# A change to a kernel

A Trainium2 kernel in raw Bass. Each change is traced through the code before it is run; then its result is given, and at the end why.

## The inputs

From the reference program:

~~~python
D_MODEL = 1024
BATCH = 1
SEQ = 512
DEPTH = 1
D_MIX = D_MODEL
N_GROUPS = 4
GROUP = D_MIX // N_GROUPS
HEAD_DIM = 64
LRU_BLOCKS = GROUP // HEAD_DIM
LRU_BLOCK_DIM = GROUP // LRU_BLOCKS
LRU_CONV = 4
LRU_C = 8.0
SC_CONV = 3
FOX_HEADS = GROUP // HEAD_DIM
NSA_HEADS = GROUP // HEAD_DIM
CMP_LEN = 32
CMP_STRIDE = 16
CMP_HIDDEN = 128
SLC_BLOCK = 64
SLC_TOPK = 16
WINDOW = 512
Q_BLOCK = 128
REL_BUCKETS = 32
REL_MAX_DIST = 128
D_FF = ((8 * D_MODEL // 3 + 255) // 256) * 256
NEG_INF = -1e30
BIG = 1e30
RMS_EPS = 1e-6
C_LRU_X = 0
C_LRU_G = C_LRU_X + GROUP
C_SC_B = C_LRU_G + GROUP
C_SC_C = C_SC_B + GROUP
C_SC_X = C_SC_C + GROUP
C_FOX_Q = C_SC_X + GROUP
C_FOX_K = C_FOX_Q + GROUP
C_FOX_V = C_FOX_K + GROUP
C_FOX_F = C_FOX_V + GROUP
C_NSA_Q = C_FOX_F + FOX_HEADS
C_NSA_KV = C_NSA_Q + GROUP
C_NSA_G = C_NSA_KV + 6 * HEAD_DIM
N_IN = C_NSA_G + 3 * NSA_HEADS
DEPTH_2 = 4
N_MIXERS = 3
GRID_W = 64
EPS = 1e-6
CONV_WIDTH = 31
NAT_HEADS = 16
NAT_MAX_KH = 8
NAT_KW = 16
def setup_inputs(seed=0):
    out = dict(first_inputs(seed))
    for name, value in second_inputs(seed + 1).items():
        if name != "x":
            out[name + "_2"] = value
    return out
def setup_inputs(seed=0):
    import zlib
    import numpy as np
    out = dict(_drawn_inputs(seed))
    spreads = {}
    factors = {'lru_b_gates': 8.0,
     'fox_f_bias': 27.944,
     'fox_qk_norm': 4.907,
     'nsa_qk_norm': 5.835,
     'nsa_gate_bias': 8.0,
     'norm_ffn': 3.622,
     'norm1_g_2': 2.846,
     'conv_b_in_2': 3.824,
     'conv_ln_g_2': 3.867,
     'conv_ln_b_2': 3.996,
     'nat_q_norm_g_2': 8.0,
     'nat_k_norm_g_2': 8.0,
     'nat_rpb_2': 50.414,
     'ret_gn_g_2': 26.617,
     'norm2_g_2': 5.169,
     'conv_dw_b_2': 3.264,
     'ffn_dw_b_2': 5.319}
    for name, (base, spread) in spreads.items():
        noise = np.random.default_rng([zlib.crc32(name.encode()), seed]).standard_normal(out[name].shape)
        drawn = base * np.exp(spread * noise) if base else spread * noise
        out[name] = __import__('jax').numpy.asarray(drawn.astype(out[name].dtype))
    for name, factor in factors.items():
        out[name] = (out[name] * factor).astype(out[name].dtype)
    return out
~~~

## The kernel

This version passes the check below. Parts that the changes do not touch are left out, as marked.

~~~python
import itertools
import math
from collections import deque
from contextlib import ExitStack
import numpy as np
import concourse.bass as bass
from concourse import mybir
T = 512
D = 1024
DC = 8
FFC = 22
EPS = 1e-6
NEG = -1.0e30
ML = 896
FF_PARTS = ((0, 8), (8, 15), (15, 22))
NRAW = 4
NSPLIT = 3
# ... lines 18 to 22 left out
WIDE = 4
# ... lines 24 to 26 left out
PARAMS = (
# ... lines 28 to 35 left out
    out, at = {}, 0
# ... lines 37 to 40 left out
POFF, NPRM = offsets(PARAMS)
COFF, NCST = offsets(CONSTS)
def linears():
# ... lines 44 to 49 left out
    for layer in range(4):
# ... lines 51 to 56 left out
        else:
            for name, n in (("in0", 12), ("in1", 12), ("in2", 12), ("out0", 8), ("in3", 12), ("out1", 8)):
                out.append((f"ret_{name}", 8, n))
# ... lines 60 to 65 stand in the diff
        return (0, 4, False), (4, 8, True), (8, mc, False)
    return (0, wide(name), True), (wide(name), mc, False)
N_TILES = sum(k * m for _, k, m in linears())
N_BLOCKS = (N_TILES + 7) // 8
class Ring:
    def __init__(self, aps, free=()):
        self.spare = deque((ap, free) for ap in aps)
    def get(self):
        return Slot(self, *self.spare.popleft())
class Slot:
    def __init__(self, ring, ap, free):
        self.ring, self.ap, self.free = ring, ap, free
    def done(self, *events):
        self.ring.spare.append((self.ap, events))
class Waits:
    def __init__(self, e):
        self.e, self.passed = e, {}
    def wait_ge(self, sem, value):
        if self.passed.get(id(sem), 0) < value:
            self.passed[id(sem)] = value
            self.e.wait_ge(sem, value)
class Count:
    def wait_ge(self, *a):
        return self
    def then_inc(self, *a):
        return self
# ... lines 92 to 96 left out
def build(nc, wst, xin, prm, cst, gatew, cmpw1, cmpw2, relm, natb, rope, dist, out):
# ... lines 98 to 101 left out
    MUL, ADD, SUB, MAX, MIN = ALU.mult, ALU.add, ALU.subtract, ALU.max, ALU.min
    AX = mybir.AxisListType.X
    with ExitStack() as ctx:
        def sb(name, shape, dt=f32):
            return ctx.enter_context(nc.sbuf_tensor(name, shape, dt))
        def sem(name):
            return ctx.enter_context(nc.semaphore(name))
        X = sb("X", [128, 8, T])
# ... lines 110 to 113 left out
        RAW = sb("RAW", [128, NRAW, 1024])
        WH = sb("WH", [128, NSPLIT, 1024], f32r)
        WL = sb("WL", [128, NSPLIT, 1024], f32r)
        PT = sb("PT", [128, 2, 4, T])
        BI = sb("BI", [128, 4, ML])
        PRM = sb("PRM", [128, NPRM])
        CST = sb("CST", [128, NCST])
        TT = sb("TT", [128, NTILE, T])
# ... lines 122 to 127 left out
        G8 = sb("G8", [128, 8])
        GT = sb("GT", [128, 4, 12])
        PSB = [ctx.enter_context(nc.psum_tensor(f"PS{i}", [128, T], f32)) for i in range(8)]
        raw_in = [sem(f"raw_in{i}") for i in range(NRAW)]
        x_in = [sem(f"x_in{k}") for k in range(8)]
        prm_in, prm2_in, cst_in, cst2_in = sem("prm_in"), sem("prm2_in"), sem("cst_in"), sem("cst2_in")
        gw_in, w1_in, w2_in, swap_in = sem("gw_in"), sem("w1_in"), sem("w2_in"), sem("swap_in")
        bias_in = [sem(f"bias_in{i}") for i in range(4)]
        hi_made, lo_made = sem("hi_made"), sem("lo_made")
        dve_made, act_made, pool_made, pe_made = sem("dve_made"), sem("act_made"), sem("pool_made"), sem("pe_made")
        out_stored = sem("out_stored")
        counted, value = {}, {}
        def did(s, *events, by=1):
            n = counted.get(id(s), 0) + by
            counted[id(s)] = n
            for event in events:
                value[event] = (s, n)
            return s, by
        def at(event):
            return value.get(event, (None, 0)) if counted["dry"] else value[event]
# ... lines 148 to 151 left out
        ident, ones, bones = cc("ident", 128), cc("ones", 128), cc("bones", 128)
        mask = cc("mask", ML)
# ... lines 154 to 160 left out
        n1 = POFF["norm1"]
# ... lines 162 to 171 left out
        def walk(steps):
            ids = itertools.count()
            def step(name, *args):
                i = next(ids)
                if name in steps:
                    steps[name](i, *args)
                return i
            tiles = Ring([TT[:, i, :] for i in range(NTILE)])
            pads = Ring([PD[:, i, :] for i in range(NPAD)])
            banks = Ring([p[:, :] for p in PSB])
            state = {"tile": 0, "loaded": 0, "split": 0, "small": 0, "beat": 0}
# ... lines 183 to 185 left out
            def small(n=1):
# ... lines 187 to 189 left out
                state["small"] += n
                return SM[:, a:a + n]
            def load_block():
                if state["loaded"] < N_BLOCKS:
                    step("load_block", state["loaded"])
                    state["loaded"] += 1
            def split_block():
                step("split_block", state["split"])
                state["split"] += 1
                load_block()
# ... lines 200 to 214 stand in the diff
            load_block()
            load_block()
            fetch(W2[:, :], cmpw2, w2_in, "w2")
            fetch(CST[:, 384:NCST], cst[:, 384:NCST], cst2_in, "cst2")
            for _ in range(NRAW - 3):
                load_block()
            for h in range(4):
                fetch(BI[:, h, :], relm[h, :, :], bias_in[h], ("rel_in", h))
            fetch(GW[:, :], gatew, gw_in, "gw")
            fetch(PRM[:, n1:NPRM], prm[:, n1:NPRM], prm2_in, "prm2")
# ... lines 225 to 238 left out
            def flush_ready():
                for queue in (soon, bg):
                    if queue and queue[0][0] <= state["tile"]:
                        queue.popleft()[1]()
                        return
            def mac(bank, mv, k, kc):
                b, j, closes = take_tile()
                h, l, made = mv[k]
                ends = k == kc - 1
                group = ("group", state["tile"])
# ... lines 249 to 257 stand in the diff
                        flush()
                    for bank in group:
                        done = mac(bank, mv, k, kc)
                        if k == kc - 1:
                            ended.append(done)
                        flush_ready()
# ... lines 264 to 282 stand in the diff
                    while (bg or soon) and len(tiles.spare) < ROOM:
                        next_step()
                    evac(m, bank, done)
            def by_tokens(mv, evac):
                group = [banks.get() for _ in range(4)]
                for k, (h, l, made) in enumerate(mv):
                    four = [take_tile() for _ in range(4)]
                    b, j = four[0][0:2]
                    ends = k == len(mv) - 1
                    for t, bank in enumerate(group):
# ... lines 293 to 299 left out
            def split_to(k, src, made, buf=None):
# ... lines 301 to 306 left out
            def norm_chunk(n, k, *x_made, first=False):
# ... lines 308 to 317 left out
            def norm_stats(n):
                n["rs"] = tiles.get()
                n["rs_made"] = rsqrt_of(n["rs"], n["sq"], n["sum"], ones, D)
# ... lines 321 to 328 left out
            def add_x(bank, m, *made):
                i = step("add_x", m, bank.ap, made)
                bank.done((i, "x"))
                return (i, "x")
# ... lines 333 to 354 left out
            def to_tokens(buf, made, dst):
# ... lines 356 to 364 left out
            def attend(units, every, beside={}):
# ... lines 366 to 369 left out
                def scores(n):
                    x = units[n]
                    W = x["W"]
# ... lines 373 to 387 left out
                def turn(n):
                    ss, sp, made = flight[n]
                    W = units[n]["W"]
# ... lines 391 to 427 left out
                at0 = max(state["tile"] + 4, state["beat"])
                for n in range(len(units) + 3):
                    bg.append((at0 + every * n, beat(n)))
                state["beat"] = at0 + every * (len(units) + 3)
            step("set_eps")
# ... lines 433 to 439 stand in the diff
            step("gain", G8[:, 1:2], pcol("nsa_qk"), 0.125, "g8b", ())
            n_mix = norm
            mixed = [None] * 8
            def out_norm(g, bufs, made):
# ... lines 444 to 446 left out
                def go():
                    r = tiles.get()
                    q = rsqrt_of(r, acc, (i, "sum"), ones, 256)
# ... lines 450 to 483 left out
            def lru_gate(c, bank, made):
# ... lines 485 to 494 left out
                def end():
# ... lines 496 to 591 left out
            def nsa_kv(j, bank, made):
                b = tiles.get()
                z = scaled(b.ap, bank, n_mix, made, b.free)
                if j == 0:
# ... lines 596 to 605 left out
                    def product(l0):
                        def f():
                            if l0 == 0:
                                st["cb"] = banks.get()
# ... lines 610 to 614 left out
                            j = step("cmp_gelu", hid.ap, hid.free, bk.ap, (i, "mm"))
                            bk.done((j, "f"))
                            st["hid"] = (hid, (j, "f"))
                            for s in blk:
                                s.done((i, "mm"))
                            for k in range(8):
                                fetch(X[:, k, :], xin[k, :, :], x_in[k], ("x_back", k), (i, "mm"))
                        return f
                    def go():
                        hid, h_made = st["hid"]
                        b0, ht, b1, b2 = banks.get(), tiles.get(), banks.get(), banks.get()
                        sq, r = tiles.get(), tiles.get()
                        i = step("cmp_kv", hid.ap, h_made, b0.ap, b0.free, ht.ap, ht.free, b1.ap, b1.free,
# ... lines 628 to 658 left out
            def nsa_q(c, bank, made):
# ... lines 660 to 707 left out
                for u in (3, 2, 1, 0):
                    for br in range(2):
                        units.append(dict(
                            q=b.ap, k=[kb.ap, other.ap] if br == 0 else [other.ap, kb.ap], made=(qt, kt, swapped), u=u,
                            W=128 * (u + 1), extra=None, bias=[causal(BI[:, 2 * c + p, :], u) for p in range(2)],
# ... lines 713 to 721 left out
            def mix_evac(m, bank, made):
                f, arg = MIX[m]
# ... lines 724 to 730 stand in the diff
                    x_made = add_x(bank, m, made, *((("x_back", m),) if x_back else ()))
                    if nxt is not None:
                        norm_chunk(nxt, m, x_made)
                return evac
            def ffn(norm, nxt, layer, final=False):
# ... lines 736 to 749 left out
                def conv(m, bank, made, off):
# ... lines 751 to 762 left out
                    else:
# ... lines 764 to 766 left out
                        hid[m // 2] = split_to(m // 2, b.ap, (j, "m"), b)
                fn = plain if layer is None else conv
                for n, (a, b) in enumerate(FF_PARTS):
                    hid.clear()
                    linear(norm["mv"], 2 * (b - a), lambda m, bank, made: fn(m, bank, made, a),
# ... lines 772 to 795 stand in the diff
                diag = Ring([PT[:, i, j, :] for i in range(2) for j in range(4)], (*pt_free[0], *pt_free[1]))
                flat = BI[:, :, :].rearrange("p a b -> p (a b)")
                stage = Ring([flat[:, T * i:T * i + T] for i in range(7)], bias_free)
# ... lines 799 to 848 left out
                def evac(m, bank, made):
# ... lines 850 to 884 left out
                cur["dg"] = diagonals(0)
                linear(norm["mv"], 16, evac, mid=lambda: norm_stats(norm), pace=1)
# ... lines 887 to 892 stand in the diff
                for k, (o, made) in enumerate(outs):
                    i = step("center", o.ap, cur["d"].ap, (made, cur["mean"]))
                    s = tiles.get()
                    j = step("square", s.ap, o.ap, ((i, "o"), *s.free))
                    j = step("add_up", k, var.ap, var.free, s.ap, (j, "sq"))
# ... lines 898 to 903 stand in the diff
                    y = banks.get()
                    ys.spare.append((y.ap, y.free))
                mv = []
                scales = [step("ln_scale", outs[0][0].ap, var.ap, (rs, "rs"))]
                for k, (o, _) in enumerate(outs):
# ... lines 909 to 913 left out
                    o.done((i, "silu"))
                    y.done((i, "lo"))
# ... lines 916 to 922 stand in the diff
                cur = {}
                slot_free = [bias_free] * 4
                turned = Ring([PT[:, i, j, :] for i in range(2) for j in range(4)], (*pt_free[0], *pt_free[1]))
                def evac(m, bank, made):
# ... lines 927 to 1009 left out
                        later(beat(n), 4 + 3 * n)
                linear(norm["mv"], 24, evac, mid=lambda: norm_stats(norm), pace=1)
# ... lines 1012 to 1018 stand in the diff
                fetch(sinv, rope[1, :, :], bias_in[2], "sin", *bias_free)
                fetch(dv, dist, bias_in[3], "dist", *bias_free)
                mvs = [None] * 8
                dm_free = [bias_free]
                rt = G8[:, 4:8]
                def start():
                    norm_stats(norm)
                    st["rope"] = step("rope_scale", norm["rs"].ap, norm["rs_made"])
                    def turn():
                        bank = banks.get()
# ... lines 1029 to 1033 left out
                def head(h):
# ... lines 1035 to 1124 left out
                    linear(norm["mv"], 4, gate, pace=1)
# ... lines 1126 to 1128 left out
                    return cur
                for h in range(4):
                    p_made = head(h)["p"]
# ... lines 1132 to 1138 stand in the diff
                if layer in (0, 3):
                    bias_free = conv_layer(norm, n2, layer // 3, bias_free)
                elif layer == 1:
# ... lines 1142 to 1146 left out
            assert state["tile"] == N_TILES and not bg and not soon
        def tensor(e):
            w = Waits(e)
            def mac(i, o, after, first, last, b, j, h, l, events):
# ... lines 1151 to 1162 stand in the diff
                for event in after:
                    w.wait_ge(*at(event))
                w.wait_ge(*at(("lo", b)))
# ... lines 1166 to 1168 left out
                if events:
                    t.then_inc(*did(pe_made, *events))
            def rsqrt(i, rs, rs_free, acc, made, mat, n, bank, bank_free):
# ... lines 1172 to 1175 left out
                e.matmul(bank, mat, acc, start=True, stop=True).then_inc(*did(pe_made, (i, "mm")))
            def turn4(src, bank, n, event):
                for b in range(n):
                    t = e.transpose(bank[:, 128 * b:128 * b + 128], src[:, 128 * b:128 * b + 128], ident)
                t.then_inc(*did(pe_made, event))
            def to_tokens(i, src, n, made, dst, dst_free, bank, bank_free):
# ... lines 1182 to 1186 left out
            def pair_scores(i, q, k, made, u, W, extra, pair, pair_free, sp, s_free, bias, bias_made, mx, nm, sm):
                for event in (*pair_free, *made):
                    w.wait_ge(*at(event))
                for p in range(2):
                    t = e.matmul(pair[p][:, 0:W], half(q, p)[:, 128 * u:128 * u + 128], half(k[p], p)[:, 0:W],
                                 start=True, stop=extra is None)
                    if extra is None:
                        t.then_inc(*did(pe_made, (i, "sc", p)))
# ... lines 1195 to 1200 left out
            def pair_turn(i, sp, n, made, tp, bank_free, parts, slot_free):
# ... lines 1202 to 1204 left out
                for p in range(2):
# ... lines 1206 to 1210 left out
                    t.then_inc(*did(pe_made, (i, "tr", p)))
            def pair_values(i, o, u, v, pp, start, stop, after):
# ... lines 1213 to 1218 left out
                t.then_inc(*did(pe_made, (i, "pv")))
            def nat_scores(i, q, k, qk_made, u, pair, pair_free, s, s_free, bias, h, mx, nm, sm):
# ... lines 1221 to 1223 left out
                for p in range(2):
                    e.matmul(pair[p][:, 0:NKEY], half(q, p)[:, 128 * u:128 * u + 128], half(k, p)[:, a:a + NKEY],
                             start=True, stop=True).then_inc(*did(pe_made, (i, "sc", p)))
# ... lines 1227 to 1231 left out
            def nat_values(i, o, u, v, slot, after):
# ... lines 1233 to 1238 left out
                t.then_inc(*did(pe_made, (i, "pv")))
# ... lines 1240 to 1253 left out
            def cmp_product(i, l0, bk, bk_free, blk, made):
# ... lines 1255 to 1262 left out
                t.then_inc(*did(pe_made, (i, "mm")))
            def cmp_kv(i, hid, made, b0, b0_free, ht, ht_free, b1, b1_free, b2, b2_free, sq, sq_free):
# ... lines 1265 to 1267 left out
                e.transpose(b0[:, 0:64], hid[0:64, 0:128], ident[0:64, 0:64]).then_inc(*did(pe_made, (i, "tr")))
# ... lines 1269 to 1276 left out
            def cmp_norm(i, sq, made, bk, bk_free, r, r_free):
# ... lines 1278 to 1280 left out
                e.matmul(bk[:, 0:31], bones, sq[:, 0:31], start=True, stop=True).then_inc(*did(pe_made, (i, "mm")))
            def cmp_scores(i, c, q, made, sc, sc_free, b0, b0_free, b1, b1_free, mx):
                for event in (*made, *b0_free, *b1_free):
                    w.wait_ge(*at(event))
                for p, bk in enumerate((b0, b1)):
# ... lines 1286 to 1288 left out
                    t.then_inc(*did(pe_made, (i, "m", p)))
            def cmp_turn(i, sc, made, bks, pcs):
                pr = by31(sc[:, 0:256], 8)
                for p, (bk, bk_free) in enumerate(bks):
# ... lines 1293 to 1297 left out
                    t.then_inc(*did(pe_made, (i, "tr") if p else (i, "tr", 0)))
            def cmp_values(i, o, pc, after):
                for event in after:
                    w.wait_ge(*at(event))
                e.matmul(o, VC[0:31, 0:64], pc[0:31, 0:T], start=False, stop=True).then_inc(*did(pe_made, (i, "mm")))
            def pe_taps(i, dgs, dg_made, pad, u_made, bk, bk_free, event):
# ... lines 1304 to 1309 left out
                t.then_inc(*did(pe_made, event))
            def add_up(i, k, d, d_free, o, o_made):
# ... lines 1312 to 1315 left out
                e.matmul(d, ones, o, start=k == 0, stop=k == 7).then_inc(*did(pe_made, (i, "mm")))
# ... lines 1317 to 1322 left out
            def rs_tokens(i, rs, rs_made, rt, bank, bank_free):
# ... lines 1324 to 1327 left out
            def ret_values(i, u, v, made, pt, bank, bank_free, s6, mv, rs):
# ... lines 1329 to 1332 left out
                t.then_inc(*did(pe_made, (i, "mm")))
            def ret_out(i, c, os, made, bank, bank_free, g, g_made, gain):
                for event in bank_free:
                    w.wait_ge(*at(event))
                w.wait_ge(*at(made))
                for u in range(4):
# ... lines 1339 to 1345 stand in the diff
                ret_values=ret_values, ret_out=ret_out))
        def scalar(e):
            w = Waits(e)
            table = [None]
            LNEXP = "natural_log_exp_and_others"
            def ln_exp():
# ... lines 1352 to 1361 stand in the diff
                e.activation(HH[:, k, :], src, ACT.Copy).then_inc(*did(act_made, (i, "hi")))
            def norm_chunk(i, k, gain, x_made, first, s, s_free, sq, total):
                for event in x_made:
                    w.wait_ge(*at(event))
                x = X[:, k, :]
                if first:
                    e.activation(XH[:, k, :], x, ACT.Copy, scale=gain).then_inc(*did(act_made, (i, "hi")))
# ... lines 1369 to 1371 left out
            def rsqrt(i, rs, rs_free, acc, made, mat, n, bank, bank_free):
# ... lines 1373 to 1376 left out
                w.wait_ge(*at((i, "mm")))
# ... lines 1378 to 1380 left out
            def square(i, s, src, after):
                for event in after:
                    w.wait_ge(*at(event))
                e.activation(s, src, ACT.Square).then_inc(*did(act_made, (i, "sq")))
# ... lines 1385 to 1393 left out
            def to_tokens(i, src, n, made, dst, dst_free, bank, bank_free):
# ... lines 1395 to 1397 left out
                e.activation(dst[:, 0:128 * n], bank[:, 0:128 * n], ACT.Copy).then_inc(*did(act_made, (i, "tok")))
            def pair_scores(i, q, k, made, u, W, extra, pair, pair_free, sp, s_free, bias, bias_made, mx, nm, sm):
# ... lines 1400 to 1404 left out
            def pair_turn(i, sp, n, made, tp, bank_free, parts, slot_free):
                for event in slot_free:
                    w.wait_ge(*at(event))
                for m, (slot, bank) in enumerate(parts):
                    w.wait_ge(*at((i, "tr", m if len(parts) == 2 else 1)))
                    e.activation(slot, bank, ACT.Copy).then_inc(*did(act_made, (i, "pt", m)))
# ... lines 1411 to 1417 left out
            def nat_turn(i, s, made, slot, slot_free, bank, bank_free):
# ... lines 1419 to 1421 left out
                e.activation(slot, bank, ACT.Copy).then_inc(*did(act_made, (i, "pt")))
            def sigmoid(i, o, src, bias, after):
# ... lines 1424 to 1426 left out
                e.activation(o, src, ACT.Sigmoid, scale=1.0, bias=bias).then_inc(*did(act_made, (i, "sig")))
# ... lines 1428 to 1499 left out
            def cmp_norm(i, sq, made, bk, bk_free, r, r_free):
# ... lines 1501 to 1503 left out
                w.wait_ge(*at((i, "mm")))
# ... lines 1505 to 1513 left out
            def cmp_turn(i, sc, made, bks, pcs):
                for p in range(2):
# ... lines 1516 to 1518 left out
                    e.activation(pcs[p][0][0:31, 0:T], bks[p][0][0:31, :], ACT.Copy).then_inc(
# ... lines 1520 to 1526 left out
            def pool_tap(i, s, after, src, gain, po, first, po_made):
                for event in after:
                    w.wait_ge(*at(event))
                e.activation(s, src, ACT.Copy, scale=gain).then_inc(*did(act_made, (i, "t")))
# ... lines 1531 to 1538 left out
            def ln_out(i, k, o, made, y, y_free, gain, bias):
# ... lines 1540 to 1545 left out
                e.activation(HH[:, k, :], y, ACT.Copy).then_inc(*did(act_made, (i, "hi")))
# ... lines 1547 to 1551 left out
            def decay(i, nl, lg, lg_made, free):
                ln_exp()
                w.wait_ge(*at((i, "min")))
                e.activation(dm, dm, ACT.Exp).then_inc(*did(act_made, (i, "dm")))
            def to_values(i, v, bank, rt, after):
                for event in after:
                    w.wait_ge(*at(event))
                e.activation(v, bank, ACT.Copy, scale=rt).then_inc(*did(act_made, (i, "v")))
            def ret_values(i, u, v, made, pt, bank, bank_free, s6, mv, rs):
                ln_exp()
                w.wait_ge(*at((i, "stats")))
# ... lines 1563 to 1570 stand in the diff
                cmp_scores=cmp_scores, cmp_turn=cmp_turn, diagonals=diagonals, pool_tap=pool_tap,
                tables=tables, ln_rsqrt=ln_rsqrt, ln_out=ln_out, ret_gains=ret_gains, decay=decay,
                to_values=to_values, ret_values=ret_values))
        def vector(e):
# ... lines 1575 to 1577 left out
            def gain(i, o, src, factor, event, after):
                for x in ("prm", *after):
                    w.wait_ge(*at(x))
                e.tensor_scalar(o, src, factor, None, MUL).then_inc(*did(dve_made, event))
            def clear(i, o, free):
                for event in free:
                    w.wait_ge(*at(event))
                e.memset(o, 0.0).then_inc(*did(dve_made, (i, "zero")))
            def norm_chunk(i, k, gain, x_made, first, s, s_free, sq, total):
                x = X[:, k, :]
                if not first:
                    for event in x_made:
                        w.wait_ge(*at(event))
                    e.tensor_scalar(XH[:, k, :], x, gain, None, MUL).then_inc(*did(dve_made, (i, "hi")))
                w.wait_ge(*at((i, "hi")))
                e.scalar_tensor_tensor(XL[:, k, :], x, gain, XH[:, k, :].bitcast(f32), MUL, SUB).then_inc(
# ... lines 1594 to 1598 left out
            def add_x(i, m, bank, made):
                for event in made:
                    w.wait_ge(*at(event))
                e.tensor_tensor(X[:, m, :], bank, X[:, m, :], ADD).then_inc(*did(dve_made, (i, "x")))
            def scaled(i, dst, bank, rs, after):
                for event in after:
                    w.wait_ge(*at(event))
                e.tensor_tensor(dst, bank, rs, MUL).then_inc(*did(dve_made, (i, "z")))
# ... lines 1607 to 1609 left out
            def pair_scores(i, q, k, made, u, W, extra, pair, pair_free, sp, s_free, bias, bias_made, mx, nm, sm):
# ... lines 1611 to 1668 left out
            def decay_gains(i):
                w.wait_ge(*at("prm"))
# ... lines 1671 to 1674 left out
                e.tensor_scalar(c_w, c_u, 1.0, 1e-30, SUB, ADD).then_inc(*did(dve_made, "lru_w"))
# ... lines 1676 to 1699 left out
            def lru_scan(i, xc, r, g, th, j):
                w.wait_ge(*at((j, "l2")))
                e.tensor_tensor(th, th, xc, SUB).then_inc(*did(dve_made, (i, "less")))
# ... lines 1703 to 1706 left out
            def gates(i, g, made, bank, bank_free):
# ... lines 1708 to 1710 left out
                w.wait_ge(*at("cst2"))
# ... lines 1712 to 1714 left out
            def forget_exp(i, y, w_, u, e_, made, free):
# ... lines 1716 to 1718 left out
                e.tensor_scalar(y, y, PRM[c4, POFF["fg_bias"]:POFF["fg_bias"] + 1], None, ADD).then_inc(
# ... lines 1720 to 1723 left out
            def forget_log(i, u, e_, l, wt, i0):
# ... lines 1725 to 1727 left out
                e.tensor_scalar(wt, u, 1.0, 1e-30, SUB, ADD).then_inc(*did(dve_made, (i, "w")))
                w.wait_ge(*at((i, "w")))
                e.reciprocal(wt, wt).then_inc(*did(dve_made, (i, "wr")))
            def forget_sum(i, l, wt, u, e_, w_, cbuf, free, j):
# ... lines 1732 to 1738 left out
                e.tensor_tensor(w_, u, w_, SUB).then_inc(*did(dve_made, (i, "f")))
# ... lines 1740 to 1749 left out
            def cmp_block(i, l0, b, made, blk, free):
# ... lines 1751 to 1753 left out
                e.memset(blk, 0.0).then_inc(*did(dve_made, (i, "zero")))
                w.wait_ge(*at(made))
                w.wait_ge(*at((i, "zero")))
                for br in range(2):
                    r = slice(64 * br, 64 * br + 64)
                    o = blk[r].rearrange("p (l n) -> p l n", n=64)[:, :, 32 * br:32 * br + 31]
                    src = b[r, 16 * (l0 // 16):16 * (l0 // 16) + 496]
                    src = src.rearrange("p (n l) -> p l n", l=16)[:, l0 % 16:l0 % 16 + 8, :]
# ... lines 1762 to 1777 left out
            def cmp_scores(i, c, q, made, sc, sc_free, b0, b0_free, b1, b1_free, mx):
# ... lines 1779 to 1793 left out
                e.tensor_tensor(pr, pr, mx.unsqueeze(2).to_broadcast([128, 8, 31]), SUB).then_inc(
# ... lines 1795 to 1821 left out
            def dve_taps(i, ci, c, a, b, own, own_free, two, two_free, pe_event, pad, taps, bias, u_made):
                for n in range(a, b):
                    if n == 0:
# ... lines 1825 to 1827 left out
                        e.tensor_scalar(own, pad[:, 0:T], taps[0], bias, MUL, ADD).then_inc(
                            *did(dve_made, ("tap", ci, c, 0)))
                        continue
                    if n == 1 and c == 7:
                        for event in two_free:
                            w.wait_ge(*at(event))
                        e.tensor_scalar(two, pad[:, 1:1 + T], taps[1], None, MUL).then_inc(
# ... lines 1835 to 1838 left out
                    e.scalar_tensor_tensor(bank, pad[:, n:n + T], taps[n], bank, MUL, ADD).then_inc(
# ... lines 1840 to 1858 left out
            def ln_out(i, k, o, made, y, y_free, gain, bias):
                w.wait_ge(*at((i, "hi")))
                e.tensor_tensor(HL[:, k, :], y, HH[:, k, :].bitcast(f32), SUB).then_inc(*did(dve_made, (i, "lo")))
            def ret_gains(i, e_, u, l, w_, lg, nl):
# ... lines 1863 to 1865 left out
                e.tensor_scalar(w_, u, 1.0, 1e-30, SUB, ADD).then_inc(*did(dve_made, (i, "w")))
# ... lines 1867 to 1895 left out
            def rs_tokens(i, rs, rs_made, rt, bank, bank_free):
                w.wait_ge(*at((i, "tr")))
                e.tensor_copy(rt, bank[:, 0:T:128]).then_inc(*did(dve_made, (i, "rt")))
# ... lines 1899 to 1905 left out
            def rotate_2(i, bank, x2, a, x1, c, free, made, i0):
# ... lines 1907 to 1912 left out
                e.tensor_tensor(x1, x1, a, SUB).then_inc(*did(dve_made, (i, "x1")))
                w.wait_ge(*at((i, "x2c")))
                e.tensor_tensor(x2, x2, c, ADD).then_inc(*did(dve_made, (i, "x2")))
            def ret_scores(i, j, qk, qk_made, bank, bank_free, pt, after):
                for event in after:
                    w.wait_ge(*at(event))
                w.wait_ge(*at((i, "mm")))
                e.scalar_tensor_tensor(PT[:, pt, j, :], bank, 0.0625, dm[:, 384 - 128 * j:896 - 128 * j], MUL,
                                       MUL).then_inc(*did(dve_made, (i, "p")))
            def ret_values(i, u, v, made, pt, bank, bank_free, s6, mv, rs):
                w.wait_ge(*at((i, "mm")))
# ... lines 1924 to 1926 left out
            def ret_centre(i, o, bank, mean, rs, after):
                for event in after:
                    w.wait_ge(*at(event))
                e.tensor_scalar(o, bank, mean, rs, SUB, MUL).then_inc(*did(dve_made, (i, "o")))
# ... lines 1931 to 1934 left out
            walk(dict(
                set_eps=set_eps, gain=gain, clear=clear, norm_chunk=norm_chunk, add_x=add_x, scaled=scaled,
                head_gain=head_gain, pair_scores=pair_scores, pair_normalise=pair_normalise, nat_scores=nat_scores, nat_normalise=nat_normalise,
# ... lines 1938 to 1943 left out
                rope_scale=rope_scale, rs_tokens=rs_tokens, rotate_1=rotate_1, rotate_2=rotate_2,
                ret_scores=ret_scores, ret_values=ret_values, ret_centre=ret_centre, ret_out=ret_out))
# ... lines 1946 to 1951 stand in the diff
            def split_to(i, k, src, made):
                w.wait_ge(*at((i, "hi")))
                e.tensor_tensor(HL[:, k, :], src, HH[:, k, :].bitcast(f32), SUB).then_inc(*did(pool_made, (i, "lo")))
            def norm_chunk(i, k, gain, x_made, first, s, s_free, sq, total):
# ... lines 1956 to 1959 left out
            def pool_tap(i, s, after, src, gain, po, first, po_made):
# ... lines 1961 to 1966 left out
        def sync(e):
            w = Waits(e)
            def fetch(i, dst, src, s, event, after):
                for x in after:
                    w.wait_ge(*at(x))
                e.dma_start(dst, src).then_inc(*did(s, event, by=16))
            def load_block(i, b):
                if b >= NRAW:
                    w.wait_ge(*at(("lo", b - NRAW)))
                e.dma_start(RAW[:, b % NRAW, :], wst[b, :, :]).then_inc(*did(raw_in[b % NRAW], ("raw", b), by=16))
# ... lines 1977 to 1985 left out
        def _(e):
            sync(e)
        @block.vector
        def _(e):
            vector(e)
        @block.scalar
        def _(e):
            scalar(e)
        @block.gpsimd
        def _(e):
            gpsimd(e)
        @block.tensor
        def _(e):
# ... lines 1999 to 2019 left out
def kernel(**inp):
# ... lines 2021 to 2028 left out
    w_in = g["w_in"][0]
# ... lines 2030 to 2044 left out
    W = {"w_in": np.concatenate(parts, axis=1), "w_out": np.concatenate([g["w_out"][0][128 * k:128 * k + 128] for k in OUT_ORDER])}
# ... lines 2046 to 2075 left out
    at = 0
    for name, kc, mc in linears():
# ... lines 2078 to 2116 left out
    prm = np.ascontiguousarray(np.concatenate([p[n] for n, _ in PARAMS], axis=1))
# ... lines 2118 to 2154 left out
~~~

## The check

Each version is built for the chip and then run in the instruction-level simulator with its race detector on. The run must end, and the outputs must be finite and agree with the reference within bounds. A version can fail by a data race, a semaphore race, a deadlock, NaN or inf, wrong values, a read of memory that it has not written, or a refusal by the build. The simulator fills memory that was never written with NaN and refuses most reads of bytes that still belong to an earlier tile. The race detector takes semaphore waits and drains, with what follows from them, as order. Queue order serves between TensorE's matmuls and transposes, except in the row-tile case below; on another engine it does not order a compute instruction's write after an earlier compute instruction's read, whatever the distance. It also counts as data races, when nothing orders them, two engines on one PSUM bank and 32-partition quadrant, reads included; two matmuls from different row tiles of one tiling mode into one bank and quadrant; and two Pool instructions in which different Q7 cores both read or both write the same 16 partitions, the cores being counted from each operand's start partition. A wait on an engine's compute instruction covers its earlier compute instructions. Most reads of SBUF or PSUM bytes last written under another tensor's name are refused, padding included.

## Change 1, to the kernel above

~~~diff
--- before.py
+++ after.py
@@ -60,6 +60,8 @@
         ffn(f"ffn2_{layer}")
     return out
 def wide(name):
+    if name == "w_in":
+        return 2
     return WIDE if "_down" in name or name.startswith(("w_out", "conv_out", "nat_out", "ret_out1")) else 0
 def spans(name, mc):
     if name.startswith("ret_in"):
@@ -200,15 +202,21 @@
             def take_tile():
                 b, j = divmod(state["tile"], 8)
                 if j == 0:
-                    while state["split"] < min(b + (NSPLIT if b else 2), N_BLOCKS):
+                    while state["split"] < min(b + NSPLIT, N_BLOCKS):
                         split_block()
                 state["tile"] += 1
                 return b, j, j == 7 or state["tile"] == N_TILES
             def fetch(dst, src, s, event, *after):
                 step("fetch", dst, src, s, event, after)
-            fetch(PRM[:, 0:n1], prm[:, 0:n1], prm_in, "prm")
-            fetch(X[:, 0, :], xin[0, :, :], x_in[0], ("x", 0))
             load_block()
+            step("fetch_act", PRM[:, 0:n1], prm[:, 0:n1], prm_in, "prm")
+            step("fetch_act", X[:, 0, :], xin[0, :, :], x_in[0], ("x", 0))
+            z = tiles.get()
+            zero = step("clear", z.ap, ())
+            bank = banks.get()
+            i = step("warm", bank.ap, (), z.ap[:, 0:128], z.ap[:, 0:256], (zero, "zero"), 5)
+            bank.done((i, "mm"))
+            z.done((i, "mm"))
             for k in range(1, 8):
                 fetch(X[:, k, :], xin[k, :, :], x_in[k], ("x", k))
             fetch(CST[:, 0:384], cst[:, 0:384], cst_in, "cst")
@@ -249,9 +257,9 @@
                 events = ((("used", b),) if closes else ()) + ((group,) if ends else ())
                 step("mac", bank.ap, (*(bank.free if k == 0 else ()), made), k == 0, ends, b, j, h, l, events)
                 return group
-            def first_wide(mv, evac, mid, late):
+            def first_wide(mv, evac, mid, late, wide):
                 kc = len(mv)
-                group = [banks.get() for _ in range(WIDE)]
+                group = [banks.get() for _ in range(wide)]
                 ended = []
                 for k in range(kc):
                     if k == late:
@@ -264,19 +272,19 @@
                 if mid is not None:
                     mid()
                 flush()
-                for m in range(WIDE):
+                for m in range(wide):
                     evac(m, group[m], ended[m])
-            def linear(mv, mc, evac, mid=None, pace=0, wide=False, late=0):
+            def linear(mv, mc, evac, mid=None, pace=0, wide=0, late=0):
                 kc = len(mv)
                 if wide:
-                    first_wide(mv, evac, mid, late)
-                for m in range(WIDE if wide else 0, mc):
+                    first_wide(mv, evac, mid, late, wide)
+                for m in range(wide, mc):
                     bank = banks.get()
                     for k in range(kc):
                         done = mac(bank, mv, k, kc)
                         if pace and k % pace == pace - 1:
                             flush_ready()
-                    if m == 0 and mid is not None:
+                    if m == 0 and mid is not None and not wide:
                         mid()
                     if not pace:
                         flush()
@@ -433,7 +441,7 @@
             norm = new_norm("norm_mix")
             for k in range(8):
                 norm_chunk(norm, k, ("x", k), "prm", first=True)
-                if k == 0:
+                if k in (0, 2):
                     split_block()
             fetch(W1, cmpw1, w1_in, "w1", norm["sum"], norm["mv"][7][2])
             step("gain", G8[:, 0:1], pcol("fox_qk"), 0.125, "g8a", ())
@@ -724,7 +732,7 @@
                 f(arg, bank, made)
                 if m == 6:
                     step("decay_gains")
-            linear(norm["mv"], 22, mix_evac, mid=lambda: norm_stats(norm), pace=1)
+            linear(norm["mv"], 22, mix_evac, mid=lambda: norm_stats(norm), pace=1, wide=2)
             norm_end(norm)
             def residual(nxt, x_back=False):
                 def evac(m, bank, made):
@@ -772,24 +780,28 @@
                            mid=lambda: norm_stats(norm) if n == 0 else None)
                     mv = [hid[k] for k in range(b - a)]
                     if n < len(FF_PARTS) - 1:
-                        linear(mv, 8, lambda m, bank, made: add_x(bank, m, made), wide=True)
+                        linear(mv, 8, lambda m, bank, made: add_x(bank, m, made), wide=WIDE)
                         continue
                     norm_end(norm)
                     if final:
                         def end(m, bank, made):
                             x_made = add_x(bank, m, made)
                             fetch(out[m, :, :], X[:, m, :], out_stored, ("out", m), x_made)
-                        linear(mv, 8, end, wide=True)
+                        linear(mv, 8, end, wide=WIDE)
                     else:
-                        linear(mv, 8, residual(nxt), wide=True)
+                        linear(mv, 8, residual(nxt), wide=WIDE)
             step("gain", G8[:, 2:3], pcol("nat_q"), 0.125, "g8c", ("prm2",))
             n_ffn = new_norm("norm_ffn")
-            linear(mixed, 8, residual(n_ffn, x_back=True), wide=True, late=6)
+            linear(mixed, 8, residual(n_ffn, x_back=True), wide=WIDE, late=6)
             norm = new_norm("norm1")
             ffn(n_ffn, norm, None)
             bias_free = (st["max"],)
             pt_free[0] = tuple(x for _, free in st["rows"].spare for x in free)
             pt_free[1] = ()
+            def keep_warm(n):
+                bank = banks.get()
+                i = step("warm", bank.ap, bank.free, ones, mask[:, 0:T], "cst2", n)
+                bank.done((i, "mm"))
             def conv_layer(norm, nxt, ci, bias_free):
                 cur = {}
                 outs = []
@@ -887,6 +899,7 @@
                 norm_end(norm)
                 pool_taps(cur["ch"], TAPS_POOL[7] // 2, TAPS_POOL[7])
                 flush()
+                keep_warm(3)
                 finish(cur["ch"])
                 step("tables")
                 var = banks.get()
@@ -898,6 +911,7 @@
                     s.done((j, "mm"))
                 cur["d"].done((i, "o"))
                 pt_free[0] = pt_free[1] = ((j, "mm"),)
+                keep_warm(5)
                 rs = step("ln_rsqrt", var.ap, (j, "mm"))
                 ys = Ring([])
                 for _ in range(2):
@@ -916,7 +930,7 @@
                     mv.append((HH[:, k, :], HL[:, k, :], (i, "lo")))
                 var.done((scales[7], "n"))
                 banks.spare.extend(ys.spare)
-                linear(mv, 8, residual(nxt), wide=True)
+                linear(mv, 8, residual(nxt), wide=WIDE)
                 return tuple(x for _, free in stage.spare for x in free)
             def nat_layer(norm, nxt, bias_free):
                 mv = [None] * 8
@@ -1012,7 +1026,7 @@
                 norm_end(norm)
                 i = step("ret_gains", *(small(8) for _ in range(6)))
                 st["lg"] = (i, "lg")
-                linear(mv, 8, residual(nxt), wide=True, late=7)
+                linear(mv, 8, residual(nxt), wide=WIDE, late=7)
                 return (st["max"],)
             def ret_layer(norm, nxt, bias_free):
                 fetch(cosv, rope[0, :, :], bias_in[1], "cos", *bias_free)
@@ -1132,7 +1146,7 @@
                     if h == 2:
                         linear(list(mvs), 8, lambda m, bank, made: add_x(bank, m, made), pace=1)
                 norm_end(norm)
-                linear(mvs, 8, residual(nxt), wide=True, late=4)
+                linear(mvs, 8, residual(nxt), wide=WIDE, late=4)
                 return (p_made,)
             for layer in range(4):
                 n2 = new_norm("norm2", 8 * layer)
@@ -1151,12 +1165,19 @@
                 wh, wl = (x[:, b % NSPLIT, 128 * j:128 * j + 128] for x in (WH, WL))
                 for event in after:
                     w.wait_ge(*at(event))
-                w.wait_ge(*at(("lo", b)))
+                w.wait_ge(*at("lo_first" if b == 0 and j < 4 else ("lo", b)))
                 e.matmul(o, wh, h, start=first, stop=False)
                 e.matmul(o, wh, l, start=False, stop=False)
                 t = e.matmul(o, wl, h, start=False, stop=last)
                 if events:
                     t.then_inc(*did(pe_made, *events))
+            def warm(i, bank, free, w0, x0, made, n):
+                for event in free:
+                    w.wait_ge(*at(event))
+                w.wait_ge(*at(made))
+                for _ in range(n):
+                    t = e.matmul(bank[:, 0:x0.shape[1]], w0, x0, start=True, stop=True)
+                t.then_inc(*did(pe_made, (i, "mm")))
             def mac_tokens(i, o, after, first, last, b, j, t, h, l, events):
                 wh, wl = (x[:, b % NSPLIT, 128 * j:128 * j + 512] for x in (WH, WL))
                 hs, ls = (x[:, 128 * t:128 * t + 128] for x in (h, l))
@@ -1339,7 +1360,7 @@
                     t = e.transpose(bank[:, 128 * u:128 * u + 128], os[u][:, 128 * c:128 * c + 128], ident)
                 t.then_inc(*did(pe_made, (i, "tr")))
             walk(dict(
-                mac=mac, mac_tokens=mac_tokens, rs_tokens=rs_tokens, rsqrt=rsqrt, to_tokens=to_tokens, pair_scores=pair_scores, pair_turn=pair_turn,
+                mac=mac, warm=warm, mac_tokens=mac_tokens, rs_tokens=rs_tokens, rsqrt=rsqrt, to_tokens=to_tokens, pair_scores=pair_scores, pair_turn=pair_turn,
                 pair_values=pair_values, lru_gates=lru_gates,
                 nat_scores=nat_scores, nat_turn=nat_turn, nat_values=nat_values, gates=gates, cmp_product=cmp_product, cmp_kv=cmp_kv, cmp_norm=cmp_norm, cmp_scores=cmp_scores,
                 cmp_turn=cmp_turn, cmp_values=cmp_values, pe_taps=pe_taps, add_up=add_up, ret_scores=ret_scores,
@@ -1352,10 +1373,16 @@
                 if table[0] != LNEXP:
                     e.preload_act_table_set(LNEXP)
                     table[0] = LNEXP
+            def fetch_act(i, dst, src, s, event):
+                e.dma_start(dst, src).then_inc(*did(s, event, by=16))
             def split_block(i, b):
                 w.wait_ge(*at(("raw", b)))
                 if b >= NSPLIT:
                     w.wait_ge(*at(("used", b - NSPLIT)))
+                if b == 0:
+                    e.activation(WH[:, 0, 0:512], RAW[:, 0, 0:512], ACT.Copy).then_inc(*did(hi_made, "hi_first"))
+                    e.activation(WH[:, 0, 512:1024], RAW[:, 0, 512:1024], ACT.Copy).then_inc(*did(hi_made, ("hi", 0)))
+                    return
                 e.activation(WH[:, b % NSPLIT, :], RAW[:, b % NRAW, :], ACT.Copy).then_inc(*did(hi_made, ("hi", b)))
             def split_to(i, k, src, made):
                 w.wait_ge(*at(made))
@@ -1563,8 +1590,9 @@
                 e.activation(rs, mv[:, 1:2], ACT.Ln, scale=1.0, bias=eps).then_inc(*did(act_made, (i, "ln")))
                 w.wait_ge(*at((i, "ln")))
                 e.activation(rs, rs, ACT.Exp, scale=-0.5).then_inc(*did(act_made, (i, "rs")))
+            ln_exp()
             walk(dict(
-                split_block=split_block, split_to=split_to, norm_chunk=norm_chunk, rsqrt=rsqrt, square=square,
+                fetch_act=fetch_act, split_block=split_block, split_to=split_to, norm_chunk=norm_chunk, rsqrt=rsqrt, square=square,
                 two_squares=two_squares, to_tokens=to_tokens, pair_scores=pair_scores, pair_turn=pair_turn, nat_scores=nat_scores, nat_turn=nat_turn, sigmoid=sigmoid, gelu=gelu,
                 gelu_from=gelu_from, taps=taps, ffn_taps=ffn_taps, silu=silu, decay_gains=decay_gains, lru_gates=lru_gates, lru_roots=lru_roots, lru_scan=lru_scan,
                 forget_exp=forget_exp, forget_log=forget_log, cmp_gelu=cmp_gelu, cmp_kv=cmp_kv, cmp_norm=cmp_norm,
@@ -1946,6 +1974,14 @@
         def gpsimd(e):
             w = Waits(e)
             def split_block(i, b):
+                if b == 0:
+                    w.wait_ge(*at("hi_first"))
+                    e.tensor_tensor(WL[:, 0, 0:512], RAW[:, 0, 0:512], WH[:, 0, 0:512].bitcast(f32), SUB).then_inc(
+                        *did(lo_made, "lo_first"))
+                    w.wait_ge(*at(("hi", 0)))
+                    e.tensor_tensor(WL[:, 0, 512:1024], RAW[:, 0, 512:1024], WH[:, 0, 512:1024].bitcast(f32),
+                                    SUB).then_inc(*did(lo_made, ("lo", 0)))
+                    return
                 w.wait_ge(*at(("hi", b)))
                 e.tensor_tensor(WL[:, b % NSPLIT, :], RAW[:, b % NRAW, :], WH[:, b % NSPLIT, :].bitcast(f32),
                                 SUB).then_inc(*did(lo_made, ("lo", b)))
~~~

### Trace

1. Hunks in order.
 - `wide`: `w_in` gets width 2, so `spans` orders its weight tiles differently.
 - `take_tile`: block 0 asks for 3 split blocks, not 2.
 - Start: `PRM` and `X[:, 0, :]` move to a new step `fetch_act`, on `prm_in` and `x_in[0]`; a tile is cleared and a bank gets five `warm` matmuls.
 - `first_wide`/`linear`: the width becomes a number.
 - Norm loop: a second `split_block` at k = 2.
 - `w_in` linear: `wide=2`. Other calls: `wide=WIDE`, still 4.
 - `conv_layer`: `keep_warm(3)` and `keep_warm(5)`, one bank each.
 - `tensor`: `lo_first` for the first four tiles, and `warm`.
 - `scalar`: `fetch_act`, block 0 split in halves, early `ln_exp()`.
 - `gpsimd`: block 0 split in halves.

2. Does the weight order agree with the consumer? The layout has `return (0, wide(name), True), (wide(name), mc, False)`, so for `w_in` columns 0 and 1 come first as one interleaved span, then 2 to 21. `first_wide` takes two banks and runs `for k in range(kc): ... for bank in group`: tiles k0m0, k0m1, k1m0, and so on to k7m1, 16 tiles. The rest runs m = 2..21 with 8 tiles each, 160 more; 176 = 22*8. Assuming that True means chunk-major, as it does for the existing width-4 users, the order agrees. `mid` runs once: in `first_wide`, and `and not wide` stops a second call, which could not come anyway since m starts at 2.

3. Can the earlier splits exhaust slots? Loads before the norm loop: 1, 2, then `NRAW - 3` = 1, so blocks 0 to 3 in four RAW slots. The splits at k = 0 and k = 2 take blocks 0 and 1; the first `take_tile` has min(0 + 3, N_BLOCKS) = 3 and takes block 2. WH slots 0, 1, 2 are all fresh, and `if b >= NSPLIT` asks nothing. At b = 1 the target is 4: block 3 waits `("used", 0)`, raised by tile 7, already issued. Each split loads one more: block 4 waits `("lo", 0)`, which comes from a split already queued. No cycle here.

4. Is the half split of block 0 ordered? ScalarE raises `hi_made` to 1 for `hi_first`, 2 for `("hi", 0)`. Pool waits 1, writes WL 0:512 and raises `lo_made` to 1; waits 2, writes 512:1024 and raises it to 2. Later blocks count from 3 by the same `did`. TensorE tiles j = 0..3 read columns 0 to 511 behind `lo_first`, and j = 4..7 read 512 to 1023 behind `("lo", 0)`. `load_block` for b = 4 waits `lo_made` >= 2, after both halves were read. Both halves are full-partition accesses, so each Q7 core keeps its own partitions. This closes.

5. Is the first `warm` legal? `clear` memsets the whole tile z on VectorE and raises `(zero, "zero")`; `warm` waits it. The operands are [128,128] and [128,256] fp32, the output `bank[:, 0:256]`, half of a 2 KiB bank, with `start=True` each time. The Trainium skill says a matmul output must fit one bank, and it does. The bank and tile return with `(i, "mm")`, raised by the last of the five matmuls, and the next owners receive that as their free event.

6. `keep_warm` reads `ones` and 512 columns of `mask`, waiting only `cst2`. `ones` lies in the first 384 columns, fetched under `cst`. TensorE has run `rsqrt` with `ones` many layers earlier; the line where it waits for `cst` is left out. The bank's free events are all awaited before the write, so replacing them with `(i, "mm")` loses no order. `conv_layer` asks for `var` soon after; the number of banks held at the first `keep_warm` is in omitted lines. Nothing printed shows it empty.

7. Does `fetch_act` keep the event numbers? `did` keeps one count per semaphore, shared by all engines: `n = counted.get(id(s), 0) + by`, then `value[event] = (s, n)`. This numbers events in the order in which Python runs the engine functions, not in execution order. It is sound where one engine makes all the increments of a semaphore.
 - `prm_in` has only the event `"prm"`, now raised by ScalarE alone: 16. Closes.
 - `x_in[0]` is not alone. The product step of `nsa_kv` still runs `fetch(X[:, k, :], xin[k, :, :], x_in[k], ("x_back", k), (i, "mm"))` for k = 0..7, on the sync queue. So `x_in[0]` has `("x", 0)` from ScalarE and `("x_back", 0)` from sync.

8. What numbers result? Formerly sync walked both: x = 16, x_back = 32. Now sync's walk skips `fetch_act`, as its steps have no such name, and sees only x_back. The printed registrations are sync first, then vector, scalar, gpsimd and tensor. The dry pass and the clearing of `counted` are in omitted lines, but `did` overwrites `value` in the emitting pass as well, and without a reset between passes all the passing code's numbers would double, so a reset stands there. If the bodies run in registration order, sync gives `("x_back", 0)` = 16 and ScalarE's `fetch_act` then gives `("x", 0)` = 32.

9. Who waits on that? The first norm step is `norm_chunk(norm, k, ("x", k), "prm", first=True)`; ScalarE's body has `for event in x_made: w.wait_ge(*at(event))`. Its `fetch_act` for this event was walked earlier in the same body, so `at(("x", 0))` is (x_in[0], 32) whatever the dry pass gave.
 At run time the ACT-queue DMA brings `x_in[0]` to 16. The other 16 come from the x_back DMA, which sync issues only after `(i, "mm")` of the last `cmp_product`. That matmul consumes a projection of the normed X, whose chunk 0 ScalarE is still waiting to make. ScalarE stands at 16 of 32, and TensorE, VectorE and sync come to rest behind it. The cycle is closed.

10. Could the order save it? Only if ScalarE's body were walked before sync's in the emitting pass; then x = 16, x_back = 32. The printed order is the opposite. A dry pass in another order does not help, since `value` is overwritten. Chunks 1 to 7 still have both fetches on sync and keep 16 and 32.

11. Other places: the ACT DMAs write fresh bytes of `PRM` and `X`, which are disjoint from sync's `PRM[:, n1:NPRM]` and X chunks 1 to 7. The Trainium skill lists ACT as an HWDGE issuer, so a plain load there is legal. The early `ln_exp()` sets `table[0]` consistently before any activation.

12. Weighing: splits, warm matmuls and tile order show no printed fault. The shared count on `x_in[0]` makes ScalarE's first norm chunk wait for 32 while only 16 can arrive before it proceeds. With x_back numbered 16 a missed reload wait would also follow, but that lies beyond the stall. The forecast is a deadlock at the start; the remaining doubt is the order in which the block runs its bodies.

Verdict before the run: it deadlocks (chance of passing: 12 in 100).

### Result

The version deadlocked.

~~~text
DeadlockException: Deadlock detected!
simulate(): machine quiescent with 12 timeline(s) still parked — deadlock:
  Core 0: ACT waits for SP, SP waits for PL, PL waits for ACT.
  Core 0: ACT is stuck at I-5872 (EventSemaphore, just before kernel.py:1395): x_in0 (Sem104) is 16 and must be >= 32. SP I-108 (DMACopy, kernel.py:2008) would add 16, but comes 19 instructions after I-73, where SP is stuck.
  Core 0: SP is stuck at I-73 (DMACopy, kernel.py:2012): lo_made (Sem125) is 0 and must be >= 2. PL I-9695 (TensorTensor, kernel.py:1979) would add 1, but PL is stuck at it; 504 more instructions would add to it.
  Core 0: PL is stuck at I-9695 (TensorTensor, kernel.py:1979): hi_made (Sem124) is 0 and must be >= 1. ACT I-5876 (Activation, kernel.py:1383) would add 1, but comes 3 instructions after I-5872, where ACT is stuck; 504 more instructions would add to it.
  Core 0: DVE is stuck at I-114
~~~

## Trying a fix

Steps 7 to 9 found this. ACT at I-5872 needs `x_in0` at 32 and it holds 16, since sync numbered `("x_back", 0)` first. A semaphore incremented by one engine alone cures the numbering; `prm_in` has one event and needs nothing.

~~~diff
--- before.py
+++ after.py
@@ -133,4 +133,5 @@
         raw_in = [sem(f"raw_in{i}") for i in range(NRAW)]
         x_in = [sem(f"x_in{k}") for k in range(8)]
+        x0_in = sem("x0_in")
         prm_in, prm2_in, cst_in, cst2_in = sem("prm_in"), sem("prm2_in"), sem("cst_in"), sem("cst2_in")
         gw_in, w1_in, w2_in, swap_in = sem("gw_in"), sem("w1_in"), sem("w2_in"), sem("swap_in")
@@ -211,5 +212,5 @@
             load_block()
             step("fetch_act", PRM[:, 0:n1], prm[:, 0:n1], prm_in, "prm")
-            step("fetch_act", X[:, 0, :], xin[0, :, :], x_in[0], ("x", 0))
+            step("fetch_act", X[:, 0, :], xin[0, :, :], x0_in, ("x", 0))
             z = tiles.get()
             zero = step("clear", z.ap, ())
~~~

`("x", 0)` becomes 16 on `x0_in` and `("x_back", 0)` becomes 16 on `x_in[0]`, whatever order the bodies are walked in. ACT passes its first norm chunk, splits block 0 and releases Pool and sync. One more semaphore is used, and the printed numbers stay well under 256. The remaining risk is a fault that the early stall hid, in the wide span of `w_in` or in the banks of `keep_warm`; neither shows in printed lines. Chance of passing: 86 in 100.

The patched version passed the check.

The run confirms that `("x", 0)` on `x0_in` and `("x_back", 0)` on `x_in[0]` are both met, and that no second fault lay behind the stall in the simulator; the patched version was not run on a chip. It cures the fault: each of the two counts has one issuing engine. It gives up one semaphore and no part of the change. No printed line shares another semaphore so. The warm matmuls and wider spans passed together, none tested alone.

## Why change 1 failed

The rule that decides the case is in `did`: an event's number is a running count per semaphore, taken in the order in which the engine bodies are walked, so it fits the run only if the increments come in that same order. Before the change sync issued both loads of chunk 0, so its program order numbered them 16 and 32, and the reload's wait for a matmul that depends on the first load made them complete in that order.

A chip would hang too, since the emitted wait cannot be met; the Trainium skill's hang page lists unsatisfiable waits as a cause. Not run.

The trace in hindsight. Steps 7 to 9 decided it, and their finding of the two issuers and of the wait for 32 holds. Step 7's sentence that the count is sound where one engine makes all the increments is too broad for DMAs: two DMAs in flight from one engine may complete in either order, so where something waits for the earlier one's count, the later one must also be ordered after the earlier one's completion, as the reload is here. Step 8 is loose on one point: without a reset the numbers would not all double, since `did` would go on from the totals of the first pass; such counts would be wrong all the same. Step 9 closes the cycle through `(i, "mm")` of `cmp_product`, a real dependency, but the reported ring is shorter: sync already stands at the load of block 4. Step 3 had that edge, "block 4 waits `("lo", 0)`", and closed it for the splits alone. The first result settles step 10's doubt about the walking order. The reset between passes in step 8, the columns of `ones` and the bank supply in step 6, and "the last `cmp_product`" in step 9 rested on left-out lines. Step 12's missed reload wait is absent from the patched version, where `x_in[0]` counts the reload alone and `x0_in` the first load.

To carry over. When a DMA moves to another engine's queue in a kernel that numbers events by a count taken while walking engine by engine, check every other increment of its semaphore: if another engine still issues one, the numbers follow the walk, and they hold only where waits make the run's increments come in that order.
